# A change to a kernel

A Trainium2 kernel in Tile. Each change is traced through the code before it is run; then its result is given, and at the end why.

## The inputs

From the reference program:

~~~python
D_MODEL = 1024
BATCH = 1
SEQ = 1024
DEPTH = 1
D_RNN = D_MODEL
RNN_HEADS = 8
RNN_BLOCK = D_RNN // RNN_HEADS
RNN_CONV = 4
RG_C = 8.0
ATT_HEADS = 8
HEAD_DIM = 128
ATT_WIDTH = ATT_HEADS * HEAD_DIM
Q_BLOCK = 128
D_FF = 3 * D_MODEL
FFN_CONV = 3
EPS = 1e-6
IN_SPLITS = (D_RNN, D_RNN, ATT_WIDTH, ATT_WIDTH, ATT_WIDTH, D_MODEL, D_MODEL)
D_IN = sum(IN_SPLITS)
kernel_name = "hybrid_rglru_stickbreak_adaln_convffn"
_drawn_inputs = setup_inputs
def setup_inputs(seed: int = 0) -> dict:
    key = jax.random.key(seed)
    ks = jax.random.split(key, 24)
    n = jax.random.normal
    L, D = DEPTH, D_MODEL
    u = jax.random.uniform(ks[10], (L, D_RNN), minval=0.9, maxval=0.999)
    a0 = u ** (1.0 / RG_C)
    lam = jnp.log(a0) - jnp.log1p(-a0)
    return {
        "x": n(ks[0], (BATCH, SEQ, D), jnp.float32),
        "c": n(ks[1], (BATCH, D), jnp.float32),
        "ada_w": n(ks[2], (L, D, 6 * D), jnp.float32) * (0.5 * D ** -0.5),
        "ada_b": n(ks[3], (L, 6 * D), jnp.float32) * 0.01,
        "norm1_g": 1.0 + 0.05 * n(ks[4], (L, D), jnp.float32),
        "w_in": n(ks[5], (L, D, D_IN), jnp.float32) * D ** -0.5,
        "conv_w": n(ks[6], (L, RNN_CONV, D_RNN), jnp.float32) * RNN_CONV ** -0.5,
        "conv_b": n(ks[7], (L, D_RNN), jnp.float32) * 0.01,
        "rg_wa": n(ks[8], (L, RNN_HEADS, RNN_BLOCK, RNN_BLOCK), jnp.float32) * RNN_BLOCK ** -0.5,
        "rg_ba": n(ks[9], (L, D_RNN), jnp.float32) * 0.01,
        "rg_wx": n(ks[11], (L, RNN_HEADS, RNN_BLOCK, RNN_BLOCK), jnp.float32) * RNN_BLOCK ** -0.5,
        "rg_bx": n(ks[12], (L, D_RNN), jnp.float32) * 0.01,
        "rg_lambda": lam.astype(jnp.float32),
        "q_norm_g": 1.0 + 0.05 * n(ks[13], (L, HEAD_DIM), jnp.float32),
        "k_norm_g": 1.0 + 0.05 * n(ks[14], (L, HEAD_DIM), jnp.float32),
        "w_out": n(ks[15], (L, D, D), jnp.float32) * D ** -0.5,
        "norm2_g": 1.0 + 0.05 * n(ks[16], (L, D), jnp.float32),
        "ffn_up": n(ks[17], (L, D, 2 * D_FF), jnp.float32) * D ** -0.5,
        "ffn_conv_w": n(ks[18], (L, FFN_CONV, 2 * D_FF), jnp.float32) * FFN_CONV ** -0.5,
        "ffn_conv_b": n(ks[19], (L, 2 * D_FF), jnp.float32) * 0.01,
        "ffn_down": n(ks[20], (L, D_FF, D), jnp.float32) * D_FF ** -0.5,
    }
def setup_inputs(seed=0):
    import zlib
    import numpy as np
    out = dict(_drawn_inputs(seed))
    spreads = {}
    factors = {'ada_b': 2.856,
     'conv_b': 5.451,
     'rg_ba': 64.0,
     'rg_bx': 25.317,
     'q_norm_g': 8.0,
     'k_norm_g': 8.0,
     'ffn_conv_b': 8.0}
    for name, (base, spread) in spreads.items():
        noise = np.random.default_rng([zlib.crc32(name.encode()), seed]).standard_normal(out[name].shape)
        drawn = base * np.exp(spread * noise) if base else spread * noise
        out[name] = __import__('jax').numpy.asarray(drawn.astype(out[name].dtype))
    for name, factor in factors.items():
        out[name] = (out[name] * factor).astype(out[name].dtype)
    return out
~~~

## The kernel

This version passes the check below. Parts that the changes do not touch are left out, as marked.

~~~python
import math
from contextlib import ExitStack
import concourse.bass as bass
import concourse.tile as tile
from concourse import mybir
from concourse._compat import with_exitstack
from concourse.masks import make_identity
F32 = mybir.dt.float32
F32R = mybir.dt.float32r
I32 = mybir.dt.int32
BF16 = mybir.dt.bfloat16
AF = mybir.ActivationFunctionType
ALU = mybir.AluOpType
P = 128
S = 1024
D = 1024
NB = D // P
H2 = 512
HEADS = 8
DFF = 3072
NF = DFF // P
# ... lines 22 to 24 left out
COLS = [("g1", 8), ("cb", 8), ("ba", 8), ("bx", 8), ("lam", 8), ("g2", 8), ("gq", 1), ("gk", 1), ("cw", 32),
        ("ab", 48), ("fb", 48), ("fw", 144)]
BUFS = {"raw": 2, "wh": 4, "wl": 4, "pre": 4, "beta": 3, "sg": 4}
# ... lines 28 to 30 left out
def trunk(ctx, tc, x, x_t, c, cols, ada_t, w_in, rg_w, w_out, ffn_up, ffn_down, out):
# ... lines 32 to 35 left out
    tt = nc.vector.tensor_tensor
    stt = nc.vector.scalar_tensor_tensor
# ... lines 38 to 40 left out
    B = ctx.enter_context(tc.tile_pool(name="B", bufs=8))
    W = ctx.enter_context(tc.tile_pool(name="W", bufs=2))
    def atile(name):
        return A.tile([P, H2], F32R, tag="a", name=name)
    def btile(name):
        return B.tile([P, S], F32, tag="b", name=name)
    def lo_of(out_, full, hi_):
        return tt(out=out_, in0=full, in1=hi_.bitcast(F32), op=ALU.subtract)
    ident = cst.tile([P, P], F32, name="ident")
    make_identity(nc, ident)
    sel = W.tile([P, 4, P], F32, tag="raw", name="sel").rearrange("p k m -> p (k m)")[:, :256].rearrange("p (a b) -> p a b", a=16)
# ... lines 52 to 67 left out
    cb = one.enter_context(tc.tile_pool(name="cb", bufs=1)).tile([P, D], F32, name="cb")
    gqs = cst.tile([P, 1], F32, name="gqs")
    def rsqrt(pool, src, p, n, scale, name):
# ... lines 71 to 74 left out
        tsc(out=m, in0=src, scalar1=scale, scalar2=EPS, op0=ALU.mult, op1=ALU.add)
        tsc(out=y, in0=m.bitcast(I32), scalar1=1, scalar2=None, op0=ALU.logical_shift_right)
        tsc(out=y, in0=y, scalar1=-1.0, scalar2=float(0x5F3759DF), op0=ALU.mult, op1=ALU.add)
        cur = y.bitcast(F32)
        for _ in range(3):
            stt(out=t, in0=cur, scalar=-0.5, in1=cur, op0=ALU.mult, op1=ALU.mult)
            tt(out=t, in0=t, in1=m, op=ALU.mult)
            stt(out=r, in0=t, scalar=1.5, in1=cur, op0=ALU.add, op1=ALU.mult)
# ... lines 83 to 90 left out
    m1 = one.enter_context(tc.tile_pool(name="m1", bufs=1))
    def wsplit(w, j, n, name, ahead=AHEAD, lo_eng=None):
        kk = 4 // n
        parts = []
        with tc.high_priority(offset=ahead):
            for i in range(NB // kk):
                raw = W.tile([P, kk, n * P], F32, tag="raw", name=f"{name}r{i}", bufs=2)
                for b in range(n):
                    nc.sync.dma_start(raw[:, :, b * P:(b + 1) * P], w[j + b, :, kk * i:kk * i + kk, :])
                wh = W.tile([P, kk, n * P], F32R, tag="wh", name=f"{name}h{i}", bufs=4)
                wl = W.tile([P, kk, n * P], F32R, tag="wl", name=f"{name}l{i}", bufs=4)
                nc.scalar.copy(wh, raw)
                (lo_eng or nc.vector).tensor_tensor(out=wl, in0=raw, in1=wh.bitcast(F32), op=ALU.subtract)
                parts.append((wh, wl))
        return parts
    def dot(t, n):
        stt(out=t, in0=t, scalar=1.0, in1=cb, op0=ALU.mult, op1=ALU.mult, accum_out=mod[:, n:n + 1])
    def modulate(t, n):
        dot(t, n)
        tt(out=mod[:, n:n + 1], in0=mod[:, n:n + 1], in1=col("ab", n), op=ALU.add)
    def halves(t, hf):
        return t[:, hf * H2:(hf + 1) * H2]
    def gemm(acc, parts, hi, lo, hfs, ks=range(NB)):
        for k in ks:
            wh, wl = parts[k // 4]
            for i, (w, r) in enumerate(((wh, hi), (wh, lo), (wl, hi))):
# ... lines 117 to 121 left out
    def load_modulation(j):
        if j == 0:
            both = m1.tile([P, 2, D], F32, tag="vh", name="ada0")
# ... lines 125 to 127 left out
        elif j % 3 < 2:
            both = m1.tile([P, 2, D], F32, tag=("vh", "vl")[j % 3], name=f"ada{j}")
            nc.sync.dma_start(both, ada_t.rearrange("(n p) k -> p n k", p=P)[:, j:j + 9:8, :])
            sh, sc = both[:, 0], both[:, 1]
        else:
            sh = m1.tile([P, D], F32, tag="ah", name=f"ada{j}", bufs=2)
            sc = m1.tile([P, D], F32, tag="al", name=f"ada{8 + j}", bufs=2)
# ... lines 135 to 137 left out
    def scale_shift(j, sc, sh):
# ... lines 139 to 141 left out
        stt(out=s1[:, j:j + 1], in0=mod[:, 8 + j:9 + j], scalar=ab1[:, j:j + 1], in1=col("g1", j),
            op0=ALU.add, op1=ALU.mult)
        return tt(out=mod[:, j:j + 1], in0=mod[:, j:j + 1], in1=col("ab", j), op=ALU.add)
    def first_split(comp, rtag, htag, ltag, eng):
        parts = []
        for i in range(2):
            raw = (W if rtag == "raw" else m1).tile([P, 4, P], F32, tag=rtag, name=f"w{comp}_0r{i}", bufs=BUFS[rtag])
            nc.sync.dma_start(raw, w_in[comp * NB, :, 4 * i:4 * i + 4, :])
            wh = (W if htag == "wh" else m1).tile([P, 4, P], F32R, tag=htag, name=f"w{comp}_0h{i}", bufs=BUFS[htag])
            wl = (W if ltag == "wl" else m1).tile([P, 4, P], F32R, tag=ltag, name=f"w{comp}_0l{i}", bufs=BUFS[ltag])
            nc.scalar.copy(wh, raw)
            eng.tensor_tensor(out=wl, in0=raw, in1=wh.bitcast(F32), op=ALU.subtract)
# ... lines 154 to 169 left out
    xnT = [btile(f"xnT{j}") for j in range(NB)]
    for j in range(NB):
        nc.sync.dma_start(xnT[j], x_t[j * P:(j + 1) * P, :])
    nc.sync.dma_start(cb, c.broadcast_to((P, D)))
    ada0 = load_modulation(0)
    first_w = {3: first_split(3, "raw", "wh", "wl", nc.gpsimd)}
# ... lines 176 to 179 left out
    with tc.high_priority(offset=AHEAD):
        for j in range(NB):
            sq = m1.tile([P, S], F32, tag="y", name=f"sq{j}", bufs=2)
            if j in WHOLE:
                last = act(halves(sq, 0), halves(xnT[j], 0), AF.Square)
                tt(out=halves(sq, 1), in0=halves(xnT[j], 1), in1=halves(xnT[j], 1), op=ALU.mult)
                terms = [(tmp, sq)]
            else:
                sh = m1.tile([P, S], F32R, tag="ah", name=f"sh{j}", bufs=2)
                sl_ = m1.tile([P, S], F32R, tag="al", name=f"sl{j}", bufs=2)
# ... lines 190 to 192 left out
                else:
                    eng = nc.gpsimd if j % 2 == 0 else nc.vector
                    eng.tensor_tensor(out=sq, in0=xnT[j], in1=xnT[j], op=ALU.mult)
                lo_of(sl_, sq, sh)
                terms = [(sel2, sh), (sel2, sl_)]
            for n, (sel_, s_) in enumerate(terms):
                for t in range(NB):
                    mm(st, sel_[:, t], s_[:, t * P:(t + 1) * P], start=(j + t + n == 0),
# ... lines 201 to 207 left out
        act(t_, st, AF.Sqrt, scale=1.0 / D, bias=eps[:R2])
        tsc(out=m, in0=st, scalar1=1.0 / D, scalar2=EPS, op0=ALU.mult, op1=ALU.add)
        nc.vector.reciprocal(r, t_)
        stt(out=t_, in0=r, scalar=-0.5, in1=r, op0=ALU.mult, op1=ALU.mult)
        tt(out=t_, in0=t_, in1=m, op=ALU.mult)
        stt(out=r, in0=t_, scalar=1.5, in1=r, op0=ALU.add, op1=ALU.mult)
        nc.vector.tensor_copy(rr, r)
        split_done = lo_of(rr[32:R2], r[32:R2], rr[32:R2])
        rbs = m1.tile([P, S], F32, tag="y", name="rbs", bufs=2)
# ... lines 217 to 219 left out
        for hf in range(2):
            after = tt(out=halves(xnT[0], hf), in0=halves(xnT[0], hf), in1=rb[hf], op=ALU.mult)
            nc.scalar.copy(halves(rbs, hf), rb[hf])
# ... lines 223 to 225 left out
    for j in range(NB):
# ... lines 227 to 231 left out
        with tc.high_priority(offset=AHEAD):
            if j > 0:
                nc.gpsimd.tensor_tensor(out=xnT[j], in0=xnT[j], in1=rbs, op=ALU.mult)
            for hf in range(2):
                sl = halves(xnT[j], hf)
                hi[j][hf] = atile(f"hh{j}_{hf}")
                lo[j][hf] = atile(f"hl{j}_{hf}")
                for dst in (hi[j][hf], sl):
                    act(dst, sl, AF.Identity, bias=mod[:, j:j + 1], scale=s1[:, j:j + 1])
                last = lo_of(lo[j][hf], sl, hi[j][hf])
# ... lines 242 to 253 left out
    tt(out=ts_, in0=ts_, in1=tu, op=ALU.mult)
    tt(out=tz, in0=ts_, in1=ts_, op=ALU.mult)
    nc.vector.memset(tu, 1.0 / 17)
    for m in (15, 13, 11, 9, 7, 5, 3, 1):
        tt(out=tu, in0=tu, in1=tz, op=ALU.mult)
        nc.vector.tensor_scalar_add(tu, tu, 1.0 / m)
    tt(out=tu, in0=tu, in1=ts_, op=ALU.mult)
    tsc(out=tz, in0=lam, scalar1=-1.0, scalar2=0.0, op0=ALU.mult, op1=ALU.max)
    stt(out=sp8, in0=tu, scalar=2.0, in1=tz, op0=ALU.mult, op1=ALU.add)
# ... lines 263 to 266 left out
    dram = ctx.enter_context(tc.tile_pool(name="dr", bufs=1, space=bass.MemoryType.DRAM))
    ybd = dram.tile([HEADS, P, S], F32, name="ybd")
    gts = dram.tile([2, D], F32, name="gts")
    rkd = dram.tile([HEADS, S], F32, name="rkd")
    x2d = dram.tile([NB, P, D], F32, name="x2d")
    h2d = dram.tile([NB, P, H2], F32, name="h2d")
    yed = dram.tile([NF, P, S], F32, name="yed")
    td = dram.tile([NF, P, S], F32, name="td")
    def proj(comp, h, evac):
        parts = wsplit(w_in, comp * NB + h, 1, f"w{comp}_{h}") if h or comp not in first_acc else None
        for hf in range(2):
# ... lines 278 to 288 left out
    def squares(st, base, hf, acc, nm):
# ... lines 290 to 292 left out
        lo_of(sl_, sq, sh)
        for s_ in (sh, sl_):
            for t in range(4):
                row = base + 4 * hf + t
                mm(st, selr[:, row], s_[:, t * P:(t + 1) * P], start=(row == 0 and s_ is sh),
                   stop=(row == 15 and s_ is sl_))
    def qk(h):
# ... lines 300 to 305 left out
        qh = B.tile([P, S], F32R, tag="b", name=f"qh{h}")
        ql = B.tile([P, S], F32R, tag="b", name=f"ql{h}")
        def evac_q(hf, acc):
            act(halves(qh, hf), acc, AF.Identity, scale=gqs)
            stt(out=halves(ql, hf), in0=acc, scalar=gqs, in1=halves(qh, hf).bitcast(F32),
                op0=ALU.mult, op1=ALU.subtract)
# ... lines 312 to 314 left out
        with tc.high_priority(offset=AHEAD):
# ... lines 316 to 322 left out
            kh = B.tile([P, S], F32R, tag="b", name=f"kh{h}")
            kl = B.tile([P, S], F32R, tag="b", name=f"kl{h}")
            for hf in range(2):
                rb = m1.tile([P, H2], F32, tag="prr", name=f"rb{h}_{hf}", bufs=4)
                nc.sync.dma_start(rb, halves(rkd[h:h + 1], hf).broadcast_to((P, H2)))
                tt(out=kg[hf], in0=rb, in1=kg[hf], op=ALU.mult)
                nc.scalar.copy(halves(kh, hf), kg[hf])
                lo_of(halves(kl, hf), kg[hf], halves(kh, hf))
        return qh, ql, kh, kl, rkq
    def values(h):
        parts = wsplit(w_in, 4 * NB + h, 2, f"wv{h}")
        vh = m1.tile([P, NB, 2 * P], F32R, tag="vh", name=f"vh{h}")
        vl = m1.tile([P, NB, 2 * P], F32R, tag="vl", name=f"vl{h}")
        for tq in range(4):
            hf = tq // 2
            acc = pp.tile([P, H2], F32, tag="acc", name=f"accv{h}_{tq}", bufs=2)
            for k in range(NB):
                wh, wl = parts[k // 2]
                for t in range(2):
                    ts_ = slice((tq % 2 * 2 + t) * P, (tq % 2 * 2 + t + 1) * P)
                    for i, (r, w) in enumerate(((hi, wh), (hi, wl), (lo, wh))):
                        mm(acc[:, t * 2 * P:(t + 1) * 2 * P], r[k][hf][:, ts_], w[:, k % 2],
                           start=(k == 0 and i == 0 and t == 0),
                           stop=(k == NB - 1 and i == 2 and t == 1), skip_group_check=True)
            with tc.high_priority(offset=AHEAD):
                sl = slice(2 * tq, 2 * tq + 2)
                src = acc.rearrange("p (t d) -> p t d", t=2)
                nc.scalar.copy(vh[:, sl], src)
                lo_of(vl[:, sl], src, vh[:, sl])
        return vh, vl
    def attention(h, y, qh, ql, kh, kl, rkq, vt):
        vh, vl = vt
        d0 = (h % 2) * P
        for g in range(NB // 2):
# ... lines 357 to 359 left out
            for e in range(2):
# ... lines 361 to 364 left out
                for i in range((qb + 4) // 4 - 1, -1, -1):
                    k0 = i * H2
                    n = min(H2, wd - k0)
                    last = right is None
# ... lines 369 to 385 left out
                    nc.vector.tensor_tensor_scan(out=rev, data0=rev, data1=rev,
                                                 initial=1.0 if last else right,
                                                 op0=ALU.mult, op1=ALU.bypass)
                    right = st[:, 0:1]
                    last_tt = tt(out=beta[:, :n], in0=beta[:, :n], in1=st[:, 1:n + 1], op=ALU.mult)
# ... lines 391 to 395 left out
                    nc.scalar.copy(ah[i][:, :nk, e], src)
                    lo_of(al[i][:, :nk, e], src, ah[i][:, :nk, e])
            ada = m1.tile([P, D], F32, tag="ada", name=f"ada{h}_{g}")
# ... lines 399 to 401 left out
            py = pp.tile([P, H2], F32, tag="py", name=f"py{h}_{g}", bufs=1)
            nkb = 2 * g + 2
            for kb in range(nkb):
                e0 = 1 if kb == 2 * g + 1 else 0
                for i, (vv, aa) in enumerate(((vh, ah), (vh, al), (vl, ah))):
                    mm(py[:, e0 * P:2 * P], vv[:, kb, d0:d0 + P], aa[kb // 4][:, kb % 4, e0:2],
                       start=(kb == 0 and i == 0), stop=(kb == nkb - 1 and i == 2))
            nc.scalar.copy(y[:, 2 * g * P:(2 * g + 2) * P], py[:, :2 * P])
# ... lines 410 to 417 left out
    def gate_row(i):
# ... lines 419 to 421 left out
        row = m1.tile([P, P], F32, tag="rs_m", name=f"gt{i}r")[:NB]
        nc.vector.tensor_copy(row, ptr)
        nc.sync.dma_start(gts[i].rearrange("(t p) -> t p", p=P), row)
    for h in range(HEADS):
        y = m1.tile([P, S], F32, tag="y", name=f"yb{h}", bufs=2)
        qkh = qk(h)
        if h % 2 == 0:
            sg = gate_b(h)
            vt = values(h)
# ... lines 431 to 436 left out
        for hf in range(2):
            tt(out=halves(y, hf), in0=halves(y, hf), in1=sg[hf], op=ALU.mult)
        nc.sync.dma_start(ybd[h], y)
    early_ga = []
    for h in range(4):
        early_ga.append(btile(f"ga{h}"))
        proj(5, h, lambda hf, acc: act(halves(early_ga[-1], hf), acc, AF.Sigmoid))
    stt(out=s2, in0=mod[:, 32:40], scalar=1.0, in1=col("g2", 0, 8), op0=ALU.add, op1=ALU.mult)
# ... lines 445 to 447 left out
    def acc_tile(name):
        return fps.tile([P, S], F32, tag="acc", name=name, bufs=3)
    m3 = ctx.enter_context(tc.tile_pool(name="m3", bufs=2, side="right"))
    wo = [[None, None] for _ in range(NB)]
    with ExitStack() as both:
        wo1 = both.enter_context(tc.tile_pool(name="wo1", bufs=1))
        def wo_rows(k, tags=None):
            h_, l_ = [], []
            for hf in range(2):
                raw = W.tile([P, H2], F32, tag="raw", name=f"wor{k}_{hf}", bufs=2)
                nc.sync.dma_start(raw, w_out[k * P:(k + 1) * P, hf * H2:(hf + 1) * H2])
                for lst, nm in ((h_, "h"), (l_, "l")):
                    if tags:
                        tag, n = tags[len(h_) + len(l_)]
# ... lines 462 to 464 left out
                nc.scalar.copy(h_[hf], raw)
                lo_of(l_[hf], raw, h_[hf])
            wo[k] = (h_, l_)
        m2 = both.enter_context(tc.tile_pool(name="m2", bufs=2))
        def proj2(comp, h):
            parts = wsplit(w_in, comp * NB + h, 1, f"w{comp}_{h}")
            acc = acc_tile(f"acc{comp}_{h}")
            gemm([halves(acc, 0), halves(acc, 1)], parts, hi, lo, (0, 1))
            return acc
        def t2(tag, h, hf, dt=F32, bufs=2):
            return m2.tile([P, H2], dt, tag=tag, name=f"{tag}{h}_{hf}", bufs=bufs)
        order = [None]
        def act_next(*args, **kw):
            with tc.issue_after(order[0]) if order[0] is not None else ExitStack():
                order[0] = act(*args, **kw).ins
        def lru_head(h):
            acc = proj2(0, h)
            raw = m2.tile([P, 2, P], F32, tag="rg", name=f"rg{h}")
            nc.sync.dma_start(raw, rg_w[h])
            gh = m2.tile([P, 2, P], F32R, tag="rgh", name=f"rgh{h}")
            gl = m2.tile([P, 2, P], F32R, tag="rgl", name=f"rgl{h}")
            nc.scalar.copy(gh, raw)
            lo_of(gl, raw, gh)
            xcs = []
            with tc.high_priority(offset=AHEAD):
                for hf in range(2):
# ... lines 491 to 493 left out
                    for d in (1, 2, 3):
                        i0 = max(0, d - o)
                        stt(out=xc[:, i0:], in0=acc[:, o + i0 - d:o + H2 - d], scalar=col("cw", (3 - d) * NB + h),
                            in1=xc[:, i0:], op0=ALU.mult, op1=ALU.add)
                    xcs.append(xc)
            rs, is_ = [], []
            for hf in range(2):
                xh, xl = t2("xh", h, hf, F32R, 1), t2("xl", h, hf, F32R, 1)
                nc.gpsimd.tensor_scalar(out=xh, in0=xcs[hf], scalar1=1.0, scalar2=None, op0=ALU.mult)
                lo_of(xl, xcs[hf], xh)
                for i, (b, nm, lst) in enumerate((("ba", "r", rs), ("bx", "i", is_))):
# ... lines 505 to 508 left out
                    dst = t2(nm, h, hf)
                    act_next(dst, pg, AF.Sigmoid, bias=col(b, h))
                    lst.append(dst)
            ths = []
            for hf in range(2):
                th = t2("th", h, hf)
                act_next(th, rs[hf], AF.Tanh, scale=sp8[:, h:h + 1])
                tt(out=is_[hf], in0=is_[hf], in1=xcs[hf], op=ALU.mult)
                ths.append(th)
            return rs, is_, ths
        def lru_tail(h, rs, is_, ths):
            as_, hs = [], []
            for hf in range(2):
# ... lines 522 to 524 left out
                stt(out=th, in0=rs[hf], scalar=1.0, in1=th, op0=ALU.add, op1=ALU.mult)
                as_.append(a)
            for hf in range(2):
                act_next(ths[hf], ths[hf], AF.Sqrt)
                tt(out=is_[hf], in0=is_[hf], in1=ths[hf], op=ALU.mult)
                y = t2("hs", h, hf)
                nc.vector.tensor_tensor_scan(out=y, data0=as_[hf], data1=is_[hf],
                                             initial=0.0 if hf == 0 else hs[0][:, H2 - 1:H2],
                                             op0=ALU.mult, op1=ALU.add)
                hs.append(y)
            return hs
        def gate(comp, h, func):
            acc = proj2(comp, h)
            gs = []
            for hf in range(2):
                gs.append(t2(f"gate{comp}", h, hf))
                with tc.high_priority(offset=AHEAD):
                    act_next(gs[hf], halves(acc, hf), func)
            return gs
        gt1 = wo1.tile([P, D], F32, name="gt1", bufs=1)
        nc.sync.dma_start(gt1, gts[0:1].broadcast_to((P, D)))
        for h in range(HEADS):
            mix.append(btile(f"mix{h}"))
            nc.sync.dma_start(mix[h], ybd[h])
            head = lru_head(h)
            gelu = gate(1, h, AF.Gelu_apprx_tanh)
            hs = lru_tail(h, *head)
            ga = gate(5, h, AF.Sigmoid) if h >= len(early_ga) else [halves(early_ga[h], hf) for hf in range(2)]
            for g in (gelu, ga):
                for hf in range(2):
                    tt(out=hs[hf], in0=hs[hf], in1=g[hf], op=ALU.mult)
            for hf in range(2):
                tt(out=halves(mix[h], hf), in0=halves(mix[h], hf), in1=hs[hf], op=ALU.add)
            if 2 <= h < 6:
                wo_rows(h - 2)
        mh = [[None, None] for _ in range(NB)]
        ml = [[None, None] for _ in range(NB)]
        for hf in range(2):
            for k in range(NB):
                mh[k][hf] = atile(f"mh{k}_{hf}")
                ml[k][hf] = atile(f"ml{k}_{hf}")
                nc.scalar.copy(mh[k][hf], halves(mix[k], hf))
                lo_of(ml[k][hf], halves(mix[k], hf), mh[k][hf])
                if hf == 0 and k < 4:
                    wo_rows(4 + k, [(("xh", 1), ("xl", 1), ("xc", 2), ("xc", 2)), (("r", 2), ("r", 2), ("th", 2), ("th", 2)),
                                    (("i", 2), ("i", 2), ("aa", 2), ("aa", 2)),
                                    (("gate1", 2), ("gate1", 2), ("gate5", 2), ("gate5", 2))][k])
        x2 = []
        def out_block(t):
            hf, ts_ = t // 4, slice((t % 4) * P, (t % 4 + 1) * P)
            xt = btile(f"x2_{t}")
            nc.sync.dma_start(xt, x[t * P:(t + 1) * P, :])
            acc = acc_tile(f"ao{t}")
            for k in range(NB):
                wh, wl = wo[k]
                for i, (m, w) in enumerate(((mh, wh), (mh, wl), (ml, wh))):
                    for nf in range(2):
                        mm(halves(acc, nf), m[k][hf][:, ts_], w[nf],
                           start=(k == 0 and i == 0), stop=(k == NB - 1 and i == 2))
            for nf in range(2):
                og = m2.tile([P, H2], F32, tag="hs", name=f"og{t}_{nf}")
                tt(out=og, in0=halves(acc, nf), in1=halves(gt1, nf), op=ALU.mult)
                tt(out=halves(xt, nf), in0=og, in1=halves(xt, nf), op=ALU.add)
            x2.append(xt)
            nc.sync.dma_start(x2d[t], xt)
            junk = m2.tile([P, D], BF16, tag="hs", name=f"junk2_{t}")
            ss = m3.tile([P, 1], F32, tag="ss", name=f"ss2_{t}")
            act(junk, xt, AF.Square, accum_out=ss)
            r2 = rsqrt(m3, ss, P, 1, 1.0 / D, f"r2_{t}")
            act(xt, xt, AF.Identity, scale=r2)
        def normed(hf, j, dsts):
            px = fps.tile([P, H2], F32, tag="px", name=f"px2{hf}_{j}", bufs=2)
            for u in range(4):
                nc.tensor.transpose(px[:, u * P:(u + 1) * P], x2[4 * hf + u][:, j * P:(j + 1) * P], ident)
            for dst in dsts:
                act(dst, px, AF.Identity, bias=mod[:, 24 + j:25 + j], scale=s2[:, j:j + 1])
        Bm = {n: ([None] * 4, [None] * 4) for n in range(1, 8)}
        for t in range(4):
            out_block(t)
# ... lines 604 to 614 stand in the diff
    H = ctx.enter_context(tc.tile_pool(name="H", bufs=24, reuse_waits="tile"))
    F = ctx.enter_context(tc.tile_pool(name="F", bufs=1, reuse_waits="tile"))
    fps = banks.enter_context(tc.tile_pool(name="ups", bufs=2, space=bass.MemoryType.PSUM, reuse_waits="tile"))
    def bank_tile(name):
# ... lines 619 to 653 stand in the diff
            ks = slice(k * P, (k + 1) * P)
# ... lines 655 to 667 stand in the diff
            es, bank = banks_of.pop(f)[1], bank_tile(f"e2_{f}")
            product(bank, f, 2, True, True)
            tt(out=halves(es, 0), in0=bank, in1=halves(es, 1), op=ALU.add)
# ... lines 671 to 677 stand in the diff
                cs[f, i] = btile(f"c{j}")
                act(cs[f, i], y, AF.Identity, bias=col("fb", j), scale=col("fw", 2 * 48 + j))
            else:
                stt(out=cs[f, i][:, d:], in0=y[:, :S - d], scalar=col("fw", (2 - d) * 48 + j), in1=cs[f, i][:, d:],
                    op0=ALU.mult, op1=ALU.add)
        def gate():
            act(cs[f, 0], cs[f, 0], AF.Gelu_apprx_tanh)
# ... lines 685 to 851 stand in the diff
            hf = part % 2
            if part < 2:
                nc.sync.dma_start(t, td[f][:, hf * H2:(hf + 1) * H2])
            else:
                nc.sync.dma_start(t, ffn_down[f * P:(f + 1) * P, hf * H2:(hf + 1) * H2])
                nc.gpsimd.tensor_tensor(out=t, in0=t, in1=halves(gt2, hf), op=ALU.mult)
            draws[f, part] = t
        def down_part(f, part):
            place = f % 7
            tile_ = htile if place in (1, 5, 6) else atile
            dparts[f, part] = tile_(f"d{part}h{f}"), tile_(f"d{part}l{f}")
            split(draws.pop((f, part)), *dparts[f, part])
        todo = [(f, part) for f in range(NF) for part in (0, 2, 3, 1)]
        at = [0, 0]
        def prepare(n, upto):
            for _ in range(n):
                if at[1] == len(todo) or todo[at[1]][0] >= upto:
                    return
                while at[0] < min(at[1] + 6, len(todo)):
                    down_load(*todo[at[0]])
                    at[0] += 1
                down_part(*todo[at[1]])
                at[1] += 1
        up(NF - 1, {1: [lambda: prepare(2, 1)], 2: [lambda: prepare(2, 1)], 3: [lambda: prepare(1, 2)],
                    4: [lambda: prepare(1, 2)], 5: [lambda: prepare(2, 2)], 6: [lambda: prepare(4, 3)],
# ... lines 877 to 884 stand in the diff
        def block_of(acc, t, f, nfs, first, last):
            hf, ts_ = t // 4, slice((t % 4) * P, (t % 4 + 1) * P)
            for i, (a, w) in enumerate(((0, 0), (0, 1), (1, 0))):
                for nf in nfs:
                    mm(halves(acc, nf), dparts[f, hf][a][:, ts_], dparts[f, 2 + nf][w], start=(first and i == 0),
                       stop=(last and i == 2))
        for g0 in range(0, NF, GRP):
            final = g0 + GRP == NF
            for hf in range(2):
                ts_of = range(4 * hf, 4 * hf + 4)
                accs = {t: fps.tile([P, S], F32, tag="d", name=f"ad{t}_{g0}", bufs=4) for t in ts_of}
                def close(t, cs_, acc):
                    tt(out=x2[t][:, cs_], in0=acc[:, cs_], in1=x2[t][:, cs_], op=ALU.add)
                    if final:
                        nc.sync.dma_start(out[t * P:(t + 1) * P, cs_], x2[t][:, cs_])
                if final and hf:
                    for t in ts_of:
                        for nfs in ((0, 1),) if t < NB - 2 else ((0,), (1,)):
                            for i in range(GRP):
                                block_of(accs[t], t, g0 + i, nfs, i == 0, i == GRP - 1)
                            close(t, slice(nfs[0] * H2, (nfs[-1] + 1) * H2), accs[t])
                else:
                    for i in range(GRP):
                        for t in ts_of:
                            block_of(accs[t], t, g0 + i, (0, 1), i == 0, i == GRP - 1)
                            if i == GRP - 1:
# ... lines 911 to 916 stand in the diff
                            prepare(4, g0 + GRP + 1)
def lay_out(inputs):
    import numpy as np
    def blocks(w):
        return w.reshape(NB, P, -1, P).transpose(2, 1, 0, 3)
    i = {name: np.asarray(a) for name, a in inputs.items()}
    names = {"g1": "norm1_g", "cb": "conv_b", "ba": "rg_ba", "bx": "rg_bx", "lam": "rg_lambda", "g2": "norm2_g",
             "gq": "q_norm_g", "gk": "k_norm_g", "cw": "conv_w", "ab": "ada_b", "fb": "ffn_conv_b", "fw": "ffn_conv_w"}
    x = i["x"][0]
    laid = {
        "x": x,
        "x_t": x.T,
        "c": i["c"],
        "cols": np.concatenate([i[names[n]].reshape(k, P) for n, k in COLS]).T,
        "ada_t": i["ada_w"][0].T,
        "w_in": blocks(i["w_in"][0]),
        "rg_w": np.stack([i["rg_wa"][0], i["rg_wx"][0]], axis=2),
        "w_out": i["w_out"][0],
        "ffn_up": blocks(i["ffn_up"][0]),
        "ffn_down": i["ffn_down"][0],
    }
    return {name: np.ascontiguousarray(a) for name, a in laid.items()}
def kernel(**inputs):
    import concourse.bacc as bacc
    from concourse.bass_utils import run_bass_kernel_spmd
    nc = bacc.Bacc("TRN2", target_bir_lowering=False, num_devices=1, dynamic_dma_scratch_size=2048)
    arrays, args = {}, []
    for name, a in lay_out(inputs).items():
        arrays[f"in_{name}_dram"] = a
        args.append(nc.dram_tensor(f"in_{name}_dram", a.shape, mybir.dt.from_np(a.dtype), kind="ExternalInput").ap())
    args.append(nc.dram_tensor("out_0_dram", (1, S, D), F32, kind="ExternalOutput").ap())
    with tile.TileContext(nc, schedule_with_timeline_sim=True) as tc:
        trunk(tc, *args)
    r = run_bass_kernel_spmd(nc, [arrays], core_ids=[0])
    return r.results[0]["out_0_dram"]
~~~

## The check

Each version is built for the chip and then run in the instruction-level simulator with its race detector on. The run must end, and the outputs must be finite and agree with the reference within bounds. A version can fail by a data race, a semaphore race, a deadlock, NaN or inf, wrong values, a read of memory that it has not written, or a refusal by the build. The simulator fills memory that was never written with NaN and refuses most reads of bytes that still belong to an earlier tile. Tile gives a tile its slot at its first write; tiles of one tag take their slots in the order in which the code first writes them, while other ready work may be reordered; a deadlock over slots is found when the kernel is built. The race detector takes semaphore waits and drains, with what follows from them, as order. Queue order serves between TensorE's matmuls and transposes, except in the row-tile case below; on another engine it does not order a compute instruction's write after an earlier compute instruction's read, whatever the distance. It also counts as data races, when nothing orders them, two engines on one PSUM bank and 32-partition quadrant, reads included; two matmuls from different row tiles of one tiling mode into one bank and quadrant; and two Pool instructions in which different Q7 cores both read or both write the same 16 partitions, the cores being counted from each operand's start partition. A wait on an engine's compute instruction covers its earlier compute instructions. Most reads of SBUF or PSUM bytes last written under another tensor's name are refused, padding included.

## Change 1, to the kernel above

~~~diff
--- before.py
+++ after.py
@@ -604,11 +604,40 @@
         for n, j0 in ((1, 0), (2, 4)):
             for i in range(4):
                 h_, l_ = atile(f"b{n}h{i}"), atile(f"b{n}l{i}")
-                hn = m3.tile([P, H2], F32, tag="hn", name=f"hn0_{j0 + i}")
+                hn = m3.tile([P, H2], F32, tag="hn", name=f"hn0_{j0 + i}", bufs=3)
                 normed(0, j0 + i, (hn, h_))
                 lo_of(l_, hn, h_)
                 nc.sync.dma_start(h2d[j0 + i], hn)
                 Bm[n][0][i], Bm[n][1][i] = h_, l_
+        def in_turn(tag, name, dt, n_w, n_f, count={}):
+            n = count[tag] = count.get(tag, -1) + 1
+            if n % (n_w + n_f) < n_w:
+                return W.tile([P, H2], dt, tag=tag, name=name, bufs=n_w)
+            return F.tile([P, H2], dt, tag=tag, name=name, bufs=n_f)
+        def part_tiles(f, n):
+            if n == 5:
+                return [F.tile([P, H2], F32R, tag=f"x1{a}", name=f"u{a}{f}_5", bufs=2) for a in "hl"]
+            return [in_turn(f"w{a}", f"u{a}{f}_{n}", F32R, 4, 1) for a in "hl"]
+        def split(full, h_, l_):
+            nc.scalar.copy(h_, full)
+            lo_of(l_, full, h_)
+        EARLY = 6
+        ups, ys, cs, raw, banks_of = {}, {}, {}, {}, {}
+        def piece(f, row, half):
+            return ffn_up[f + NF * row, :, 4 * half:4 * half + 4, :]
+        def blk(t):
+            return t.rearrange("p (k m) -> p k m", k=4)
+        def parts_of(f, n, key):
+            h_, l_ = part_tiles(f, n)
+            split(raw[f, key], h_, l_)
+            ups[f, n] = h_, l_
+        def early_weights(f, n):
+            t = raw[f, n] = W.tile([P, H2], F32, tag="raw", name=f"e{n}_{f}", bufs=2)
+            nc.sync.dma_start(blk(t), piece(f, 0, n - 1))
+            parts_of(f, n, n)
+        for f in range(2):
+            for n in (1, 2):
+                early_weights(f, n)
         for t in range(4, NB):
             out_block(t)
     banks.close()
@@ -619,35 +648,41 @@
         return fps.tile([P, H2], F32, tag="q", name=name, bufs=6)
     def htile(name, dt=F32R):
         return H.tile([P, H2], dt, tag="h", name=name)
-    def in_turn(tag, name, dt, n_w, n_f, count={}):
-        n = count[tag] = count.get(tag, -1) + 1
-        if n % (n_w + n_f) < n_w:
-            return W.tile([P, H2], dt, tag=tag, name=name, bufs=n_w)
-        return F.tile([P, H2], dt, tag=tag, name=name, bufs=n_f)
-    def part_tiles(f, n):
-        if n == 5:
-            return [F.tile([P, H2], F32R, tag=f"x1{a}", name=f"u{a}{f}_5", bufs=2) for a in "hl"]
-        return [in_turn(f"w{a}", f"u{a}{f}_{n}", F32R, 4, 1) for a in "hl"]
-    def split(full, h_, l_):
-        nc.scalar.copy(h_, full)
-        lo_of(l_, full, h_)
-    EARLY = 6
-    ORDER = (7, 6, 2, 5, 1, 3, 4)
-    ups, ys, cs, raw, banks_of = {}, {}, {}, {}, {}
-    def piece(f, row, half):
-        return ffn_up[f + NF * row, :, 4 * half:4 * half + 4, :]
-    def blk(t):
-        return t.rearrange("p (k m) -> p k m", k=4)
+    RAWS = {"R": 3, "Q": 2, "a": 1, "d": 2}
     def load(f, key, row, half):
-        t = F.tile([P, H2], F32, tag=f"raw{key}", name=f"{key}{f}", bufs=2)
-        nc.sync.dma_start(blk(t), piece(f, row, half))
-        raw[f, key] = t
+        raw[f, key] = F.tile([P, H2], F32, tag=f"raw{key}", name=f"{key}{f}", bufs=RAWS[key])
+        nc.sync.dma_start(blk(raw[f, key]), piece(f, row, half))
     def add(f, key, row, half):
         nc.gpsimd.dma_start(blk(raw[f, key]), piece(f, row, half), accum_op=ALU.add)
-    def parts_of(f, n, key):
-        h_, l_ = part_tiles(f, n)
-        split(raw[f, key], h_, l_)
-        ups[f, n] = h_, l_
+    def x1(f):
+        parts_of(f, 5, "R")
+        add(f, "R", 0, 0)
+    def x2_(f):
+        parts_of(f, 6, "R")
+        add(f, "R", 0, 1)
+    def x3(f):
+        parts_of(f, 7, "Q")
+    def x4(f):
+        parts_of(f, 3, "R")
+    def a11(f):
+        parts_of(f, 1, "Q")
+        add(f, "Q", 1, 0)
+    def a12(f):
+        parts_of(f, 2, "a")
+    def a22(f):
+        parts_of(f, 4, "d")
+    def load_r(f):
+        load(f, "R", 1, 0)
+        add(f, "R", 1, 1)
+    def load_q(f):
+        load(f, "Q", 0, 0)
+        if f < EARLY:
+            add(f, "Q", 1, 0)
+    def load_a(f):
+        if f >= EARLY:
+            load(f, "a", 0, 1)
+    def load_d(f):
+        load(f, "d", 1, 1)
     def product(bank, f, n, first, last):
         w = ups.pop((f, n))
         for k in range(4):
@@ -655,13 +690,9 @@
             for i, (a, b) in enumerate(((0, 0), (0, 1), (1, 0))):
                 mm(bank, w[a][:, ks], Bm[n][b][k], start=(first and k == 0 and i == 0),
                    stop=(last and k == 3 and i == 2), skip_group_check=True)
-    def early_weights(f):
-        for n, key in ((1, "Q"), (2, "a")):
-            load(f, key, 0, n - 1)
-            parts_of(f, n, key)
     def early(f, n):
         if n == 1:
-            banks_of[f] = bank_tile(f"e1_{f}"), F.tile([P, S], F32, tag="es", name=f"es{f}", bufs=2)
+            banks_of[f] = bank_tile(f"e1_{f}"), F.tile([P, S], F32, tag="es", name=f"es{f}", bufs=3)
             product(banks_of[f][0], f, 1, True, True)
             nc.scalar.copy(halves(banks_of[f][1], 1), banks_of[f][0])
         else:
@@ -671,7 +702,7 @@
             nc.sync.dma_start(yed[f], es)
     def conv_steps(f):
         if f < 0:
-            return {}
+            return [[]] * 5
         def taps(i, d):
             j, y = ((f, ys[f][0]), (NF + f, ys[f][1]))[i]
             if d == 0:
@@ -685,167 +716,135 @@
         def finish():
             tt(out=cs[f, 0], in0=cs[f, 0], in1=cs[f, 1], op=ALU.mult)
             nc.sync.dma_start(td[f], cs[f, 0])
-        return {1: [lambda: taps(0, 0), lambda: taps(0, 1)], 2: [lambda: taps(0, 2), lambda: taps(1, 0), lambda: taps(1, 1)],
-                3: [lambda: taps(1, 2)], 4: [gate], 5: [finish]}
+        return [[lambda: taps(0, 0), lambda: taps(0, 1)], [lambda: taps(0, 2), lambda: taps(1, 0)],
+                [lambda: taps(1, 1)], [gate, lambda: taps(1, 2)], [finish]]
+    def begin(f):
+        if f >= NF:
+            return
+        bx = bank_tile(f"bx{f}")
+        if f < EARLY:
+            yg = btile(f"yg{f}")
+            nc.sync.dma_start(yg, yed[f])
+            product(bx, f, 6, True, False)
+            yv = F.tile([P, S], F32, tag="es", name=f"yv{f}", bufs=3)
+            tt(out=halves(yv, 0), in0=bx, in1=halves(yg, 1), op=ALU.add)
+        else:
+            yg, yv = btile(f"yg{f}"), None
+            product(bx, f, 1, True, False)
+            nc.scalar.copy(halves(yg, 1), bx)
+        begun[f] = bx, yg, yv
     def up(f, extra={}):
-        was_early = f < EARLY
-        if was_early:
-            yg = ys_early.pop(f)
-        else:
-            yg = first_bank[1]
-        yv = btile(f"yv{f}")
+        is_early = f < EARLY
+        bx, yg, yv = begun.pop(f)
+        if yv is None:
+            yv = btile(f"yv{f}")
         ys[f] = yg, yv
         p1, u, v = halves(yg, 1), halves(yv, 0), halves(yv, 1)
+        by = bank_tile(f"by{f}")
         conv_ = conv_steps(f - 1)
-        bank = {}
-        if not was_early:
-            bank["x"] = first_bank[0]
-        nxt = f + 1 < NF
-        for slot, n in enumerate(ORDER, 1):
+        if not is_early:
+            order = (7, 6, 2, 5, 0, 3, 4)
+            todo = {1: [(a12, f)], 2: [(load_q, f + 2)], 3: [(a11, f + 1)], 4: [(x4, f), (x1, f + 1)],
+                    5: [(a22, f), (load_r, f + 3), (load_a, f + 1)], 6: [(x3, f + 1), (load_d, f + 1)], 7: [(x2_, f + 1)]}
+            conv_ = dict(enumerate(conv_, 1))
+        else:
+            order = (7, 5, 0, 3, 4)
+            if f + 1 < EARLY:
+                todo = {1: [(x2_, f + 1)], 2: [(x4, f)], 3: [(a22, f)] + [(x1, f + 2)] * (f + 2 < EARLY), 4: [], 5: [(x3, f + 1)]}
+            else:
+                todo = {1: [(a11, f + 1)], 2: [(x4, f), (x1, f + 1)], 3: [(a22, f)], 4: [(x3, f + 1)], 5: [(x2_, f + 1)]}
+            todo[2] = todo[2] + [(load_q, f + 2)]
+            todo[3] = todo[3] + [(load_r, f + 3), (load_a, f + 1)]
+            todo[4] = todo[4] + [(load_d, f + 1)]
+            conv_ = dict(enumerate(conv_, 1))
+        def total(dst, bank):
+            if is_early:
+                tt(out=dst, in0=bank, in1=p1, op=ALU.add)
+            else:
+                nc.scalar.copy(dst, bank)
+        for slot, n in enumerate(order, 1):
             if n == 7:
-                bank["y"] = bank_tile(f"by{f}")
-                product(bank["y"], f, 7, True, False)
+                product(by, f, 7, True, False)
             elif n == 6:
-                if was_early:
-                    bank["x"] = bank_tile(f"bx{f}")
-                product(bank["x"], f, 6, was_early, False)
-            elif n == 2 and not was_early:
-                bank["z"] = bank_tile(f"bz{f}")
-                product(bank["z"], f, 2, True, True)
+                product(bx, f, 6, False, False)
+            elif n == 2:
+                bz = bank_tile(f"bz{f}")
+                product(bz, f, 2, True, True)
             elif n == 5:
-                product(bank["x"], f, 5, False, False)
-            elif n == 1 and nxt and f + 1 >= EARLY:
-                first_bank[:] = bank_tile(f"bx{f + 1}"), btile(f"yg{f + 1}")
-                product(first_bank[0], f + 1, 1, True, False)
+                product(bx, f, 5, False, False)
+            elif n == 0:
+                begin(f + 1)
             elif n == 3:
-                product(bank["x"], f, 3, False, True)
+                product(bx, f, 3, False, True)
             elif n == 4:
-                product(bank["y"], f, 4, False, True)
-            if slot == 1 and not was_early:
-                parts_of(f, 2, "a")
-            elif slot == 2 and f + 2 < NF:
-                load(f + 2, "Q", 0, 0)
-                if f + 2 < EARLY:
-                    add(f + 2, "Q", 1, 0)
-            elif slot == 3 and nxt and f + 1 >= EARLY:
-                parts_of(f + 1, 1, "Q")
-                add(f + 1, "Q", 1, 0)
-            elif slot == 4:
-                parts_of(f, 3, "R")
-                if nxt:
-                    parts_of(f + 1, 5, "R")
-                    add(f + 1, "R", 0, 0)
-                if f + 2 < NF:
-                    load(f + 2, "R", 1, 0)
-                    add(f + 2, "R", 1, 1)
-            elif slot == 5:
-                parts_of(f, 4, "d")
-                if nxt and f + 1 >= EARLY:
-                    load(f + 1, "a", 0, 1)
-                if f + 2 < NF:
-                    load(f + 2, "d", 1, 1)
-            elif slot == 6 and nxt:
-                parts_of(f + 1, 7, "Q")
-            elif slot == 7 and nxt:
-                parts_of(f + 1, 6, "R")
-                add(f + 1, "R", 0, 1)
+                product(by, f, 4, False, True)
+            for do, g in todo.get(slot, ()):
+                if g < NF:
+                    do(g)
             if n == 6:
-                if was_early:
-                    tt(out=u, in0=bank["x"], in1=p1, op=ALU.add)
-                else:
-                    nc.scalar.copy(u, bank["x"])
-            elif n == 2 and not was_early:
-                tt(out=halves(yg, 0), in0=bank["z"], in1=p1, op=ALU.add)
+                total(u, bx)
+            elif n == 2:
+                tt(out=halves(yg, 0), in0=bz, in1=p1, op=ALU.add)
             elif n == 5:
-                if was_early:
-                    tt(out=v, in0=bank["x"], in1=p1, op=ALU.add)
-                else:
-                    nc.scalar.copy(v, bank["x"])
-                tt(out=v, in0=bank["y"], in1=v, op=ALU.subtract)
-            elif n == 1 and nxt and f + 1 >= EARLY:
-                nc.scalar.copy(halves(first_bank[1], 1), first_bank[0])
+                total(v, bx)
+                tt(out=v, in0=by, in1=v, op=ALU.subtract)
             elif n == 3:
-                if was_early:
-                    tt(out=p1, in0=bank["x"], in1=p1, op=ALU.add)
-                else:
-                    nc.scalar.copy(p1, bank["x"])
+                total(p1, bx)
             elif n == 4:
-                tt(out=u, in0=bank["y"], in1=u, op=ALU.subtract)
+                tt(out=u, in0=by, in1=u, op=ALU.subtract)
             for do in conv_.get(slot, ()):
                 do()
             for do in extra.get(slot, ()):
                 do()
-            if slot == 4 and f + 1 < EARLY:
-                ys_early[f + 1] = btile(f"yg{f + 1}")
-                nc.sync.dma_start(ys_early[f + 1], yed[f + 1])
-    first_bank, ys_early = [None, None], {}
+    begun = {}
     b11, b12, b22 = ([htile(f"n{n}_{i}", F32) for i in range(4)] for n in (11, 12, 22))
     b21 = [F.tile([P, H2], F32, tag="raw", name=f"n21_{i}", bufs=4) for i in range(4)]
     def keep(n, i, full, tile_):
         Bm[n][0][i], Bm[n][1][i] = tile_(f"b{n}h{i}"), tile_(f"b{n}l{i}")
         split(full, Bm[n][0][i], Bm[n][1][i])
     with tc.high_priority(offset=AHEAD):
-        for f in range(2):
-            early_weights(f)
         for i in range(4):
             nc.sync.dma_start(b11[i], h2d[i])
             nc.sync.dma_start(b21[i], h2d[4 + i])
+        for f in range(3):
+            load_r(f)
+    t3 = [None] * 4
     def second_half(i):
         normed(1, i, (b12[i],))
         normed(1, 4 + i, (b22[i],))
-        tt(out=b11[i], in0=b11[i], in1=b12[i], op=ALU.subtract)
-        tt(out=b12[i], in0=b12[i], in1=b22[i], op=ALU.subtract)
-        keep(7, i, b12[i], htile)
-        t2_ = m3.tile([P, H2], F32, tag="hn", name=f"t2_{i}")
-        stt(out=t2_, in0=b22[i], scalar=-1.0, in1=b11[i], op0=ALU.mult, op1=ALU.subtract)
-        keep(6, i, t2_, atile)
-        tt(out=b21[i], in0=b21[i], in1=t2_, op=ALU.add)
+        t3[i] = m3.tile([P, H2], F32, tag="hn", name=f"t3_{i}", bufs=3)
+        tt(out=t3[i], in0=b12[i], in1=b22[i], op=ALU.subtract)
+        tt(out=b12[i], in0=b11[i], in1=b12[i], op=ALU.subtract)
+        tt(out=b11[i], in0=t3[i], in1=b11[i], op=ALU.subtract)
+        nc.gpsimd.dma_start(b21[i], b11[i], accum_op=ALU.add)
+    def early_part(q):
+        if q < 2 * EARLY:
+            early_weights(q // 2, q % 2 + 1)
+    plan = {3: [lambda: keep(7, 0, t3[0], htile)], 4: [lambda: keep(7, 1, t3[1], htile)],
+            5: [lambda: keep(7, 2, t3[2], htile), lambda: x1(0)],
+            6: [lambda: keep(7, 3, t3[3], htile), lambda: keep(6, 0, b11[0], atile), lambda: keep(6, 1, b11[1], atile)],
+            7: [lambda: keep(6, 2, b11[2], atile), lambda: keep(6, 3, b11[3], atile), lambda: keep(5, 0, b12[0], atile)],
+            8: [lambda: keep(5, 1, b12[1], atile), lambda: x2_(0), lambda: load_q(0)],
+            9: [lambda: keep(5, 2, b12[2], atile), lambda: keep(5, 3, b12[3], atile), lambda: load_d(0), lambda: x1(1)],
+            10: [lambda: keep(3, 0, b22[0], htile), lambda: keep(3, 1, b22[1], htile), lambda: x3(0), lambda: load_q(1)],
+            11: [lambda: keep(3, 2, b22[2], htile), lambda: keep(3, 3, b22[3], htile), lambda: keep(4, 0, b21[0], htile),
+                 lambda: keep(4, 1, b21[1], htile)],
+            12: [lambda: keep(4, 2, b21[2], htile), lambda: keep(4, 3, b21[3], htile)]}
     with tc.manual_schedule():
-        steps = [lambda f=f, n=n: early(f, n) for f in range(EARLY) for n in (1, 2)]
-        for s_, do in enumerate(steps):
-            do()
-            if s_ % 2 == 0 and s_ // 2 + 2 < EARLY:
-                early_weights(s_ // 2 + 2)
+        for s_ in range(2 * EARLY + 1):
+            if s_ < 2 * EARLY:
+                early(s_ // 2, s_ % 2 + 1)
+                early_part(s_ + 4)
+            else:
+                begin(0)
             if 2 <= s_ < 6:
                 second_half(s_ - 2)
-            if s_ == 5:
-                load(0, "R", 1, 0)
-                add(0, "R", 1, 1)
-            if s_ == 6:
-                for i in range(4):
-                    keep(5, i, b11[i], atile)
-            elif s_ == 7:
-                parts_of(0, 5, "R")
-                add(0, "R", 0, 0)
-                load(1, "R", 1, 0)
-                add(1, "R", 1, 1)
-                for i in range(2):
-                    keep(3, i, b22[i], htile)
-            elif s_ == 8:
-                load(0, "Q", 0, 0)
-                add(0, "Q", 1, 0)
-                for i in range(2, 4):
-                    keep(3, i, b22[i], htile)
-            elif s_ == 9:
-                for i in range(2):
-                    keep(4, i, b21[i], htile)
-                load(0, "d", 1, 1)
-                load(1, "d", 1, 1)
-            elif s_ == 10:
-                parts_of(0, 7, "Q")
-                load(1, "Q", 0, 0)
-                add(1, "Q", 1, 0)
-                for i in range(2, 4):
-                    keep(4, i, b21[i], htile)
-            elif s_ == 11:
-                parts_of(0, 6, "R")
-                add(0, "R", 0, 1)
-                ys_early[0] = btile("yg0")
-                nc.sync.dma_start(ys_early[0], yed[0])
+            for do in plan.get(s_, ()):
+                do()
         for f in range(NF - 1):
             up(f)
         dparts, draws = {}, {}
-        gt2 = F.tile([P, D], F32, tag="es", name="gt2", bufs=2)
+        gt2 = F.tile([P, D], F32, tag="es", name="gt2", bufs=3)
         nc.sync.dma_start(gt2, gts[1:2].broadcast_to((P, D)))
         def down_load(f, part):
             t = in_turn("raw", f"dn{f}_{part}", F32, 2, 4)
@@ -877,8 +876,7 @@
                     7: [lambda: prepare(4, 4)]})
         banks.close()
         fps = ctx.enter_context(tc.tile_pool(name="dps", bufs=4, space=bass.MemoryType.PSUM, reuse_waits="tile"))
-        for do in [d for s_ in conv_steps(NF - 1).values() for d in s_]:
-            do()
+        last_conv = conv_steps(NF - 1)
         for t in range(NB):
             x2[t] = btile(f"x3_{t}")
             nc.sync.dma_start(x2[t], x2d[t])
@@ -911,6 +909,8 @@
                                 close(t, slice(0, S), accs[t])
                         if g0 + hf == 0:
                             prepare(4, GRP + 1)
+                            for do in last_conv[i - 1] if i else ():
+                                do()
                         elif hf == 1:
                             prepare(4, g0 + GRP + 2 + i)
                         elif i == 0:
~~~

### Trace

1. The hunks in order:
   - Hunk 1 gives tag `hn` three buffers in `m3`. It moves `in_turn`, `part_tiles`, `split`, `piece`, `blk` and `parts_of` up, and issues `early_weights` for f=0,1 through `W` tag `raw` before `out_block(4..7)`.
   - Hunk 2 replaces `load` with `RAWS` counts and adds `x1`..`load_d`.
   - Hunk 3 drops the old `early_weights` and sets tag `es` to 3.
   - Hunk 4 makes `conv_steps` return a list of five.
   - Hunk 5 adds `begin`, rewrites `up` and `second_half`, and adds `plan`.
   - Hunk 6 replaces the immediate run of `conv_steps(NF - 1)` by `last_conv = conv_steps(NF - 1)`.
   - Hunk 7 runs `last_conv[i - 1]` inside the first down group.

2. Hunk 1, slots. `hn` has 3 slots. `t3[0]` is written at s_=2, `t3[1]` at 3, `t3[2]` at 4 and `t3[3]` at 5. `keep(7, 0, ...)` stands in plan 3, so `t3[0]` is free before `t3[3]`. The early weights take counts 0 to 3 of `wh`/`wl`, all in `W` (n % 5 < 4), so `F`, which is bound later, is not touched there.

3. Is the algebra of `second_half` kept? Before: Bm5 = B11-B12, Bm7 = B12-B22, Bm6 = -B22-(B11-B12), Bm4 = B21+Bm6. After: `t3` = B12-B22; `b12` becomes B11-B12; `b11` becomes t3-B11 = B12-B22-B11; `b21` gains `b11` by an accumulating DMA from the Pool queue. `plan` keeps 7 from `t3`, 6 from `b11`, 5 from `b12`, 3 from `b22` and 4 from `b21`. These are the same values. The accumulate is on the queue that the Trainium skill's DMA page requires for it (SWDGE), and its target was written by the DMA from `h2d`, a dependency that Tile waits for.

4. Hunk 2, raw tiles. R has 3 slots: R0..R2 are loaded up front, and `load_r(3)` comes at up(0) slot 3, after `x4(0)` at slot 2. In late trips `x4(f)` is at slot 4 and `load_r(f + 3)` at slot 5. Q has 2: `load_q(2)` at up(0) slot 2 follows `x3(0)` in plan 10. The tag `a` has 1: `load_a(6)` is in up(5), `a12(6)` at up(6) slot 1, `load_a(7)` at slot 5. The tag `d` has 2, with `a22(f)` before `load_d(f + 2)`. All close.

5. Weight parts `wh`/`wl`, 5 slots in turn. At s_=0 product 0 frees a slot and count 4 goes to `F`; count 9 comes at s_=5, after product 4's use at s_=4. At s_=8 `x2_(0)` is count 12, with 9, 10, 11 live. In up(0), `x2_(1)` is 14 in `F`, consumed at slot 3 by `begin(1)`. In up(5): a11(6), x4, a22, x3(6), x2_(6), each consumed within a trip. At most four are live, and none waits for a later product.

6. Hand-over from early to late. `begin(6)` runs at up(5) slot 3 and needs `ups[6, 1]`, made by `a11(6)` at slot 1 from the Q loaded in up(4). In up(6) the order 7, 6, 2 needs x3(6), x2_(6) and a12(6), made in up(5) slots 4 and 5 and in up(6) slot 1. For early f, `begin` gives yv half 0 = bx + p1 with p1 not yet changed, as before.

7. Tag `es`, 3 slots: yv(f+1) is written at up(f) slot 3 while yv(f) is live and yv(f-1) is still read by `taps(1, 2)` at slot 4. That is exactly three. `H`: 12 sources plus 8 for Bm7 make 20; b11 and b12 are gone by s_=9, and Bm3 and Bm4 end at 24 of 24. That closes.

8. PSUM: tag `q` keeps 6 banks. In one trip bx(f), by(f), bz(f) and bx(f+1) are four. The start flags: `begin` starts bx with n 6 or n 1, and later products into bx pass False. Closes.

9. Hunks 6 and 7, indices. `last_conv[i - 1]` for i=1..5 covers all five lists if GRP is 6; the line setting GRP is left out. `td[23]` would be written in group 0, before its load in the code, since `prepare` there stops at f = GRP+1.

10. Hunks 6 and 7, tag `b`. `B` has `bufs=8`, and `btile` always uses tag `b`. After `up(NF - 1)`, `ys[23]` = yg23 and yv23. As 23 >= EARLY, yg23 came from `btile` in `begin`, and yv23 from `yv = btile(f"yv{f}")`. Both are still to be read by `taps` of `conv_steps(23)`. Before the change those taps and `finish` ran at once, ahead of the next lines. Now the next lines are:
   `for t in range(NB): x2[t] = btile(f"x3_{t}")` with `nc.sync.dma_start(x2[t], x2d[t])`.
   That is eight new tiles of tag `b`, each live until `close` in the final group, where it is last read.

11. Can these eight find slots? c22 and c46 are released by `finish` of f=22, and yg22 and yv22 by its taps, all inside up(23). Of 8 slots, 6 remain for x3_0..x3_5. x3_6 needs yg23's or yv23's slot. yg23 is last read in `taps(0, 2)`, and before it `taps(0, 0)` makes `cs[f, i] = btile(f"c{j}")` and writes it by `act`. That is a ninth new tile of tag `b`, first written in the code after x3_7.

12. Could the scheduler write c23 before x3_6? Tiles of one tag are first written in code order, and this stretch lies inside `tc.manual_schedule()` too. So c23 follows x3_6 and x3_7. x3_6 waits for the release of yg23 or yv23; yv23's release needs `taps(1, 2)`, which needs c47, also later. No x3 tile is released before the last group, which stands behind `last_conv`. The cycle is x3_6 → yg23/yv23 release → taps → c23 → x3_7 → x3_6. Nothing in the printed lines gives the cs tiles another tag or enlarges `B`. The cycle does not depend on timing.

13. Space: `es` grows by 4 KiB and `hn` by 2 KiB, and the raw tags keep 8 slots. The sum cannot be formed, because the lines opening `A` and the constants are left out; a shortage is possible but not shown.

14. Weighing: the slot cycle on tag `b` at the start of the down phase is certain on every schedule and is found at build time. A space refusal is only possible. Values and races close elsewhere. The forecast is a deadlock over the slots of `B`.

Verdict before the run: it deadlocks (chance of passing: 5 in 100).

### Result

The version deadlocked.

~~~text
DeadlockException: Deadlock detected!
Tile x3_6_13381 (needed by I-13382, InstDMACopy from kernel.py::882) is waiting for a slot of tag 'b' of pool 'B' (bufs=8); all of that tag's slots are held by x3_0_13369, x3_1_13371, x3_2_13373, x3_3_13375, x3_4_13377, x3_5_13379, yg23_13084, yv23_13145.
If the tiles on a line above must be live at the same time, raise bufs= for their tag or give some of them another tag.
  line 948, in kernel: with tile.TileContext(nc, schedule_with_timeline_sim=True) as tc:
~~~

## Trying a fix

Steps 10 to 12 found this: the message's x3_6 waits on tag 'b' of 'B' (bufs=8), held by x3_0 to x3_5, yg23 and yv23, whose readers are in the deferred `last_conv`. Loading x3_4 to x3_7 after `last_conv` keeps the deferral.

~~~diff
--- before.py
+++ after.py
@@ -878,7 +878,4 @@
         fps = ctx.enter_context(tc.tile_pool(name="dps", bufs=4, space=bass.MemoryType.PSUM, reuse_waits="tile"))
         last_conv = conv_steps(NF - 1)
-        for t in range(NB):
-            x2[t] = btile(f"x3_{t}")
-            nc.sync.dma_start(x2[t], x2d[t])
         def block_of(acc, t, f, nfs, first, last):
             hf, ts_ = t // 4, slice((t % 4) * P, (t % 4 + 1) * P)
@@ -891,4 +888,8 @@
             for hf in range(2):
                 ts_of = range(4 * hf, 4 * hf + 4)
+                if g0 == 0:
+                    for t in ts_of:
+                        x2[t] = btile(f"x3_{t}")
+                        nc.sync.dma_start(x2[t], x2d[t])
                 accs = {t: fps.tile([P, S], F32, tag="d", name=f"ad{t}_{g0}", bufs=4) for t in ts_of}
                 def close(t, cs_, acc):
~~~

In the first half, x3_0 to x3_3, yg23, yv23, c23 and c47 fill exactly eight slots. The last four are freed by taps and `finish`, and x3_4 to x3_7 follow in the second half. No space is added. This needs all five lists to run, so GRP is likely 6. A race or wrong values that the deadlock hid remain possible, but the traced paths close, so a pass is expected. Chance of passing: 82 in 100.

The patched version passed the check.

The pass bears out the slot count; the patched version was not run on a chip. The patch cures the fault: the cycle is gone and `last_conv` stays deferred. It gives up the early loads of x3_4 to x3_7. "GRP is likely 6" was a guess at a left-out line. Running every step of `conv_steps(NF - 1)` before the x3 loop would by the slot count also serve, but gives up the deferral; it was not run.

## Why change 1 failed

The check states the rule that decides: tiles of one tag are first written in code order, so a tile that waits for a slot holds back every later tile of its tag. When no slot of the tag can be freed without such a later tile, the wait never ends. Before the change, all conv steps of the last f stood ahead of the x3 loop, so each slot's readers came first.

On a chip. The build stops while the instructions are being ordered, so no program exists and nothing reaches a chip.

The trace in hindsight. The forecast was right, and steps 10 to 12 decided it.

Step 3's "the same values" holds in exact arithmetic only: the sums for Bm6 and Bm4 are grouped differently, so fp32 can round them differently. The pass shows that the result stays within the bounds.

Step 9 rested on the left-out line that sets GRP. The patched version passes, and `finish` stands in the fifth list, so all five lists run. Step 13 left space open; the patch adds no tag or buffer, so the pass settles it.

To carry over. When a change defers work that still reads tiles of a shared tag, count that tag's slots at each later first write in code order, including tiles the deferred work itself must create.
